# A change to a kernel

A Trainium2 kernel in raw Bass. Each change is traced through the code before it is run; then its result is given, and at the end why.

## The inputs

From the reference program:

~~~python
D_MODEL = 1024
BATCH = 1
SEQ = 512
DEPTH = 1
D_MIX = D_MODEL
ATT_HEADS = 8
ATT_HEAD_DIM = 64
ATT_WIDTH = ATT_HEADS * ATT_HEAD_DIM
DILATED_PATTERNS = ((128, 1), (512, 4), (2048, 16))
Q_BLOCK = 128
ROPE_THETA = 10000.0
GLA_HEADS = 4
GLA_KEY_DIM = 64
GLA_VAL_DIM = 128
GLA_KEY_WIDTH = GLA_HEADS * GLA_KEY_DIM
GLA_VAL_WIDTH = GLA_HEADS * GLA_VAL_DIM
GLA_GATE_RANK = 16
GLA_GATE_NORMALIZER = 16.0
GLA_CHUNK = 64
IN_SPLITS = (ATT_WIDTH, ATT_WIDTH, ATT_WIDTH, GLA_KEY_WIDTH, GLA_KEY_WIDTH,
             GLA_VAL_WIDTH, GLA_VAL_WIDTH, GLA_GATE_RANK)
D_IN = sum(IN_SPLITS)
N_EXPERTS = 32
TOP_K = 4
D_FF = D_MODEL
SWIGLU_LIMIT = 7.0
SWIGLU_ALPHA = 1.702
MOE_BLOCK = 128
NORM_EPS = 1e-6
N_MOD = 6
CHUNK = 64
D_MIX_2 = D_MODEL
D_POOL = D_MIX_2 // 2
POOL_WINDOWS = (2, 4, 8, 16)
N_POOL_GROUPS = len(POOL_WINDOWS)
POOL_GROUP = D_POOL // N_POOL_GROUPS
D_RWKV = D_MIX_2 - D_POOL
RWKV_HEAD = 64
N_RWKV_HEADS = D_RWKV // RWKV_HEAD
DECAY_LORA = 64
def setup_inputs(seed=0):
    out = dict(first_inputs(seed))
    for name, value in second_inputs(seed + 1).items():
        if name != "x":
            out[name + "_2"] = value
    return out
def setup_inputs(seed=0):
    import zlib
    import numpy as np
    out = dict(_drawn_inputs(seed))
    spreads = {}
    factors = {'b_gate_up': 6.79,
     'b_down': 8.0,
     'g_post_ffn': 3.218,
     'pool_scale_2': 3.828,
     'a0_2': 3.377,
     'k_k_2': 7.205,
     'k_a_2': 2.739,
     'gn_gain_2': 3.206,
     'gn_bias_2': 7.855}
    for name, (base, spread) in spreads.items():
        noise = np.random.default_rng([zlib.crc32(name.encode()), seed]).standard_normal(out[name].shape)
        drawn = base * np.exp(spread * noise) if base else spread * noise
        out[name] = __import__('jax').numpy.asarray(drawn.astype(out[name].dtype))
    for name, factor in factors.items():
        out[name] = (out[name] * factor).astype(out[name].dtype)
    return out
~~~

## The kernel

This version passes the check below. Parts that the changes do not touch are left out, as marked.

~~~python
from contextlib import ExitStack
import numpy as np
import concourse.bass as bass
from concourse import mybir
F32 = mybir.dt.float32
F32R = mybir.dt.float32r
I32 = mybir.dt.int32
U32 = mybir.dt.uint32
ALU = mybir.AluOpType
ACT = mybir.ActivationFunctionType
AX = mybir.AxisListType
P = 128
S = 512
NT = S // P
D = 1024
KT = D // P
HA, DA = 8, 64
# ... lines 18 to 22 left out
NE, TOPK = 32, 4
SLOTS = 32
QUARTERS = 4
EXTRA = (S * TOPK) // (SLOTS + 1)
NBLK = NE + EXTRA
PLACES = -(-S // SLOTS)
CODES = NE * PLACES
LINE = 32
ENDS = 2 * P
TABLE = ENDS + NE + LINE
# ... lines 33 to 38 left out
PART = CHUNK // QUARTERS
# ... lines 40 to 97 left out
def count_constant():
    codes, inside = np.arange(CODES), np.arange(P) % SLOTS
    edges = np.arange(PLACES) * SLOTS
    m = np.concatenate([codes, inside, edges]).astype(np.float32)
    return np.ascontiguousarray(np.broadcast_to(m, (P, len(m))))
def token_constant():
    token = np.arange(S, dtype=np.float32).reshape(NT, P).T
    half = (np.arange(P) // SLOTS).astype(np.float32)
    return np.ascontiguousarray(np.concatenate([token, half[:, None]], 1))
def quarter_constant():
    i = np.arange(P)
    return np.ascontiguousarray((i[:, None] // SLOTS == i[None, :] // SLOTS).astype(np.float32))
# ... lines 110 to 115 left out
        self.sem, self.n = sem, 0
    def on(self, eng, open_still=0):
# ... lines 118 to 126 left out
        self.sb = lambda n, s, dt=F32, at=None: (at or ctx).enter_context(nc.sbuf_tensor(n, s, dt))
        self.sem = lambda n: ctx.enter_context(nc.semaphore(n))
# ... lines 129 to 137 left out
        def sem(name):
            own.append(self.nc.alloc_semaphore(name))
            return own[-1]
# ... lines 141 to 146 left out
def persistent(k):
    k.x = k.sb("x", [P, NT, D])
# ... lines 149 to 153 left out
def routing(k, scope):
# ... lines 155 to 161 left out
    k.table = k.sb("table", [1, TABLE], I32, at=scope)
# ... lines 163 to 166 left out
def stage_front(k, front):
    nc, d = k.nc, k.d
    k.gate2 = k.sb("gate2", [P, D], at=front)
    k.mod = k.sb("mod", [P, 4, D], at=front)
# ... lines 171 to 180 left out
    HEAD = D // WB
    ROWS = 4 * D // WB
# ... lines 183 to 187 left out
    with ExitStack() as ctx:
        sb = lambda n, s, dt=F32: k.sb(n, s, dt, at=ctx)
        sem = k.stage_semaphores(ctx)
# ... lines 191 to 195 left out
        gain = sb("gain", [P, D])
        table = sb("rope_table", [P, NT, 2, 2, DA // 2])
# ... lines 198 to 205 left out
        normed = lambda t: k.proj[:, t, D:2 * D]
        turned = lambda q: k.proj[:, q // 2, D_IN - D + q % 2 * S:D_IN - D + (q % 2 + 1) * S]
# ... lines 208 to 300 left out
        with nc.Block() as block:
            @block.sync
            def _(sp):
                sp.dma_start(col[:], d["cols_1"]).then_inc(col_in, 16)
                sp.dma_start(k.x[:], d["x"].rearrange("(t p) n -> p t n", p=P)).then_inc(x_in, 16)
                for n, (kind, j, part) in enumerate(items):
                    if (kind, j) == ("in", 3):
                        sp.dma_start(table[:], d["rope"]).then_inc(rope_in, 16)
# ... lines 309 to 331 left out
            def _(act):
                act.dma_start(k.sq[:], d["square"][:, 0:NSQ, :]).then_inc(sq_in, 16)
                act.wait_ge(mod_zero, 1)
                act.dma_start(flat(k.mod[0:1]), d["b_mod"][:, 2 * D:]).then_inc(bias_in, 16)
# ... lines 336 to 343 left out
                act.activation(rstd[:], sumsq[:], ACT.Sqrt, scale=1.0 / D,
# ... lines 345 to 418 left out
                for t in range(NT):
                    for half in range(2):
                        act.wait_ge(x_turned, 2 * t + half + 1)
                        out = k.proj[:, 2 * half:2 * half + 2, D_IN - D:].rearrange("p a (b s) -> p a b s", b=2)
# ... lines 423 to 452 left out
            def _(pe):
# ... lines 454 to 482 left out
                def project(j, qs=range(KT)):
# ... lines 484 to 486 left out
                    for t in range(NT):
# ... lines 488 to 490 left out
                        for q in qs:
                            if j == 0 and t == 0:
                                pe.wait_ge(hT_ready, q + 1)
                            for a, b in ((0, hi), (0, lo), (1, hi)):
                                mm = pe.matmul(k.bank(4 + t)[:, 0:w], hT[:, a, q, tt], b[:, q, :],
                                               start=(q == 0 and a == 0 and b is hi),
# ... lines 497 to 607 left out
            def _(dve):
# ... lines 609 to 617 left out
                def products(n, a, first):
                    kind, j, part = items[n]
                    arrived(dve, n)
                    for q in range(KT // 2):
                        w = rows_of(n, q)
                        c = silu_c[:, KT // 2 * part + q:KT // 2 * part + q + 1]
                        for side in range(2):
                            at = slice(side * WB // 2, (side + 1) * WB // 2)
                            if part == 0 and q == 0 and first is None:
# ... lines 627 to 633 left out
                    dve.sem_inc(products_done, 1)
                def scale_products(half):
                    for part in range(2):
                        products(items.index(("scale", half, part)), acc[:, half, :], None)
                    dve.sem_inc(scale_ready, 1)
                def row_products(b):
# ... lines 640 to 646 left out
                    dve.sem_inc(row_ready, 1)
# ... lines 648 to 682 left out
                def rotate(t):
                    dve.wait_ge(proj_done, 3 * NT + t + 1)
                    x = k.proj[:, t, 0:2 * S].rearrange("p (h two n) -> p h two n", two=2, n=DA // 2)
                    cs = [table[:, t, :, c, :].unsqueeze(2).broadcast_to([P, 2, HA, DA // 2]) for c in range(2)]
# ... lines 687 to 694 left out
                    dve.sem_inc(rope_done, 1)
# ... lines 696 to 738 left out
def mixers(k, front):
# ... lines 740 to 757 left out
    k.w_out = k.sb("w_out", [P, KT, D], at=front)
    k.w_out_in = k.sem("w_out_in")
    with ExitStack() as ctx:
        sb = lambda n, s, dt=F32: k.sb(n, s, dt, at=ctx)
        sem = k.stage_semaphores(ctx)
# ... lines 763 to 810 left out
        with nc.Block() as block:
            @block.sync
            def _(sp):
# ... lines 814 to 816 left out
                sp.dma_start(d["expert_rows"].rearrange("(b p) n -> p b n", p=SLOTS)[:, NE:, :],
                             zeros[0:SLOTS, :].unsqueeze(1).broadcast_to([SLOTS, EXTRA, D])).then_inc(zeros_out, 16)
# ... lines 819 to 1025 left out
def stage_router(k, front):
    nc, d = k.nc, k.d
    with ExitStack() as ctx:
        sb = lambda n, s, dt=F32: k.sb(n, s, dt, at=ctx)
        sem = k.stage_semaphores(ctx)
        turned = k.catT
        h2 = sb("h2", [P, NT, D])
        scaled = sb("scaled", [P, D])
        junk = sb("router_junk", [P, D])
# ... lines 1035 to 1051 left out
        units = sb("units", [P, NE, PLACES])
# ... lines 1053 to 1068 left out
        y_read = sem("y_read")
# ... lines 1070 to 1083 left out
        with nc.Block() as block:
# ... lines 1085 to 1100 left out
            def _(pe):
# ... lines 1102 to 1110 left out
                def project(t, half):
                    if t >= 2 and half == 0:
                        pe.wait_ge(y_read, t - 1)
# ... lines 1114 to 1177 left out
                pe.wait_ge(y_read, NT)
# ... lines 1179 to 1196 left out
            def _(act):
                def root(part, t):
                    chain(act.activation(rstd[:, part, t:t + 1], sumsq[:, part, t:t + 1], ACT.Sqrt,
                                         scale=1.0 / D, bias=k.eps[:, 0:1]))
# ... lines 1201 to 1206 left out
                def y_norm(t):
# ... lines 1208 to 1211 left out
                    act.sem_inc(y_sumsq, 1)
                def x_norm(t):
# ... lines 1214 to 1217 left out
                    act.sem_inc(x_sumsq, 1)
# ... lines 1219 to 1236 left out
            def _(dve):
                chain = k.dve_chain.on(dve)
                over_c = lambda ap: ap.unsqueeze(1).broadcast_to([P, TOPK, NE])
                def residual(t):
# ... lines 1241 to 1244 left out
                    dve.sem_inc(y_read, 1)
# ... lines 1246 to 1264 left out
                def find_slots(t):
# ... lines 1266 to 1269 left out
                    chain(dve.tensor_tensor(past[:, :, 1:], ranked[:, t, :].unsqueeze(2).broadcast_to(
                        [P, TOPK, PLACES - 1]), edges[:, 1:].unsqueeze(1).broadcast_to(
                        [P, TOPK, PLACES - 1]), ALU.is_ge))
                    chain(dve.tensor_reduce(k.place[:, t, :], past[:, :, 1:], AX.X, ALU.add))
                    dve.scalar_tensor_tensor(k.inside[:, t, :], k.place[:, t, :], -float(SLOTS), ranked[:, t, :],
                                             ALU.mult, ALU.add)
                    chain(dve.scalar_tensor_tensor(code[:, t, :], indexf[:, t, 0:TOPK], float(PLACES),
                                                   k.place[:, t, :], ALU.mult, ALU.add))
                    if t >= 2:
                        dve.wait_ge(slots_ps, t - 1)
                    for c in range(TOPK):
                        dve.tensor_scalar(at_slot[:, t % 2, c, :], insides, k.inside[:, t, c:c + 1], None,
                                          ALU.is_equal)
                        ins = dve.tensor_scalar(at_code[t % 2][:, c, :], codes, code[:, t, c:c + 1],
                                                token[:, t:t + 1], ALU.is_equal, ALU.mult)
                    ins.then_inc(onehots_ready, 1)
                dve.wait_ge(o_root, 1)
                chain(dve.reciprocal(k.o_sums[:], k.o_sums[:]))
                for t in range(NT):
                    o = k.cat[:, t, :].rearrange("p (h n) -> p h n", h=HG)
                    scale = k.o_sums[:, t * HG:(t + 1) * HG].unsqueeze(2).broadcast_to([P, HG, DV])
                    dve.tensor_tensor(o, o, scale, ALU.mult).then_inc(cat_ready, 1)
                dve.wait_ge(x_in, 16)
                residual(0)
                make_h2(0)
                residual(1)
                make_h2(1)
                residual(2)
                make_h2(2)
                dve.wait_ge(const_in, 64)
                choose(0)
                residual(3)
                choose(1)
                make_h2(3)
                find_slots(0)
                choose(2)
                find_slots(1)
                choose(3)
                find_slots(2)
                find_slots(3)
                dve.memset(ones[:], 1.0)
                dve.wait_ge(total_ps, 1)
                total = total_bank[:, 0:NE]
                chain(dve.tensor_tensor(units[:], total.unsqueeze(2).broadcast_to([P, NE, PLACES]),
                                        edges.unsqueeze(1).broadcast_to([P, NE, PLACES]), ALU.is_gt))
                chain(dve.tensor_reduce(cnt[:, 0, :], units[:], AX.X, ALU.add))
                chain(dve.tensor_scalar(cnt[:, 0, :], cnt[:, 0, :], 1.0, None, ALU.max))
                chain(dve.tensor_tensor_scan(cnt[:, 1, :], ones[:], cnt[:, 0, :], 0.0, ALU.mult, ALU.add))
                dve.tensor_tensor(k.base[:], cnt[:, 1, :], cnt[:, 0, :], ALU.subtract)
                chain(dve.tensor_tensor(cmp[:, 0, :], cnt[:, 1, :], token[:, 0:1].broadcast_to([P, NE]),
                                        ALU.is_le))
                dve.tensor_reduce(col[:, 0:1], cmp[:, 0, :], AX.X, ALU.add)
                chain(dve.tensor_tensor(cmp[:, 1, :], cmp[:, 0, :], cnt[:, 0, :], ALU.mult))
                chain(dve.tensor_reduce(col[:, 2:3], cmp[:, 1, :], AX.X, ALU.add))
                dve.tensor_scalar(col[:, 0:1], col[:, 0:1], float(NE - 1), None, ALU.min)
                chain(dve.tensor_tensor(col[:, 3:4], token[:, 0:1], col[:, 2:3], ALU.subtract))
                dve.tensor_scalar(unit_lane[:], insides, col[:, 0:1], None, ALU.is_equal)
                chain(dve.tensor_scalar(col[:, 3:4], col[:, 3:4], float(PLACES - 1), None, ALU.min))
                dve.scalar_tensor_tensor(col[:, 1:2], col[:, 0:1], float(PLACES), col[:, 3:4], ALU.mult, ALU.add
                                         ).then_inc(plan_ready, 1)
                dve.tensor_scalar(k.table[:, ENDS:ENDS + NE], cnt[0:1, 1, :], -1.0, None, ALU.add)
                dve.tensor_copy(k.table[:, TABLE - 1:TABLE], cnt[0:1, 1, NE - 1:NE])
                dve.tensor_scalar(k.table[:, TABLE - 2:TABLE - 1], cnt[0:1, 1, NE - 1:NE], -1.0, None, ALU.add)
                dve.wait_ge(slots_ps, NT)
                dve.tensor_scalar(k.slots[:], k.bank(2)[:, 0:CODES], float(QUARTERS), token[:, NT:NT + 1], ALU.mult,
                                  ALU.add)
                dve.wait_ge(plan_ps, 1)
                dve.tensor_copy(k.lane[:], k.bank(5)[:, 2 * P:3 * P])
                dve.tensor_copy(k.table[:, 0:2 * P], k.bank(5)[0:1, 0:2 * P])
BY_DVE = (0, 1, 3, 4, 6, 8, 9, 11)
BY_ACT = (2, 5, 7, 10)
BLOCKS = STAGED // 2
def stage_experts(k):
    nc, d = k.nc, k.d
    with ExitStack() as ctx:
        sb = lambda n, s, dt=F32: k.sb(n, s, dt, at=ctx)
        sem = k.stage_semaphores(ctx)
        staging = sb("staging", [P, STAGED * CHUNK])
        ring = sb("ring", [P, RING, CHUNK - PART])
        bias = sb("bias", [P, 2, PART], F32R)
# ... lines 1350 to 1355 stand in the diff
        glu = sb("glu", [P, GLU])
        hT = sb("hiddenT", [P, 2, P])
        y = sb("y_rows", [P, D // QUARTERS])
        gsum = sb("gsum", [P, LINE])
        raw_bias = ring[:, RING - 1, 0:PART]
        hidden = glu
        raw_in = k.raw_in
        bias_in = sem("bias_in")
        bias_set = sem("bias_set")
        bias_high = sem("bias_high")
        bias_ready = sem("bias_ready")
        quarter_in = sem("quarter_in")
        pick_ready = sem("pick_ready")
        pick_used = sem("pick_used")
# ... lines 1370 to 1375 stand in the diff
        dve_filled = sem("dve_filled")
        act_filled = sem("act_filled")
        chunk_done = sem("chunk_done")
        lin_ready = sem("lin_ready")
        glu_ready = sem("glu_ready")
        hidden_ready = sem("hidden_ready")
# ... lines 1382 to 1390 stand in the diff
        def units_on(eng):
            return eng.value_load(k.table[0:1, TABLE - 1:TABLE], min_val=NE, max_val=NBLK)
        def expert_on(eng, i):
            return eng.value_load(k.table[0:1, bass.ds(i, 1)], min_val=0, max_val=NE - 1)
        def after(eng, sem, n):
            if not isinstance(n, int) or n > 0:
                eng.wait_ge(sem, n)
        def staged(i, e, c, first, size):
            if isinstance(i, int) and i == 0 and c < EARLY:
                return k.early_slab(c)[:, first:first + size]
            at = (e * (CHUNKS // 2) + c // 2) % BLOCKS
            if isinstance(at, int):
                at = (2 * at + c % 2) * CHUNK + first
                return staging[:, at:at + size]
            return staging[:, bass.ds(at * (2 * CHUNK) + (c % 2 * CHUNK + first), size)]
        def own_slot(m):
            return staging[:, m * CHUNK:(m + 1) * CHUNK]
        def filled(eng, i, pos):
            if pos in BY_ACT:
                eng.wait_ge(act_filled, i * len(BY_ACT) + (BY_ACT.index(pos) + 1))
            else:
                eng.wait_ge(dve_filled, i * len(BY_DVE) + (BY_DVE.index(pos) + 1))
        def store_of(n):
            return d["expert_rows"][bass.ds(n, SLOTS), :].rearrange("r (c n) -> c r n", c=QUARTERS)
        with nc.Block() as block:
            @block.sync
            def _(sp):
                up = lambda e, q: d["w_gate_up"][(e * KT + q) * P:(e * KT + q + 1) * P, :]
                down = lambda e, m: d["w_down"][(e * 4 + m) * P:(e * 4 + m + 1) * P, :]
                def free(c, last):
                    if c < KT:
                        sp.wait_ge(chunk_done, last * CHUNKS + (c + 1))
                    else:
                        sp.wait_ge(chunk_done, last * CHUNKS + (CHUNKS + c + 1))
                def arrived(m):
                    sp.wait_ge(raw_in[m % STAGED], 16 * (m // STAGED + 1))
                    sp.sem_inc(chunk_in, 1)
                for c in range(QUARTERS):
                    sp.dma_start(raw_bias[c * NE:(c + 1) * NE, :], d["b_gate_up"][:, c * PART:(c + 1) * PART]
                                 ).then_inc(bias_in, 16)
                sp.dma_start(quarter[:], d["quarters"]).then_inc(quarter_in, 16)
                for m in range(EARLY - AHEAD):
                    arrived(m)
                for m in range(EARLY, NE * CHUNKS):
                    e, c = m // CHUNKS, m % CHUNKS
                    old = m - STAGED
                    if old >= 0:
                        if old % CHUNKS == 0 or old == 0:
                            of = old // CHUNKS
                            last = sp.value_load(k.table[0:1, ENDS + of:ENDS + of + 1], min_val=0, max_val=NBLK - 1)
                        free(old % CHUNKS, last)
                    sp.dma_start(staging[:, m % STAGED * CHUNK:(m % STAGED + 1) * CHUNK],
                                 up(e, c) if c < KT else down(e, c - KT)).then_inc(raw_in[m % STAGED], 16)
# ... lines 1444 to 1486 stand in the diff
                    mm.then_inc(rows_ps, 1)
                def add_bias(i):
                    pe.wait_ge(pick_ready, i + 1)
                    first = not (isinstance(i, int) and i == 0)
                    if first:
                        pe.wait_ge(lin_ready, i)
                        pe.wait_ge(glu_ready, i)
                    for part in range(2):
                        mm = pe.matmul(k.bank(0), pick[:], bias[:, part, :], start=first and part == 0,
                                       stop=not first and part == 1, skip_group_check=True)
                    mm.then_inc(pick_used, 1)
                def up(i, e, qs=range(KT)):
                    first = isinstance(i, int) and i == 0
                    for q in qs:
                        if q == 0:
                            pe.wait_ge(rowsT_ready, i + 1)
                        filled(pe, i, q)
                        row = slice(q // 2 * SLOTS, (q // 2 + 1) * SLOTS)
                        for c in range(QUARTERS):
                            w = ring[:, q % RING, (c - 1) * PART:c * PART] if c else staged(i, e, q, 0, PART)
                            mm = pe.matmul(k.bank(0)[c * SLOTS:(c + 1) * SLOTS, :], rowsT[:, q % 2, row], w,
                                           start=first and q == 0, stop=not first and q == KT - 1,
                                           skip_group_check=True)
                        mm.then_inc(chunk_done, 1)
                def turn_hidden(i):
                    pe.wait_ge(hidden_ready, i + 1)
                    after(pe, hT_ready, i)
                    for b in range(2):
                        mm = pe.transpose(k.bank(2)[:, b * P:(b + 1) * P], hidden[:, b * P:(b + 1) * P], ident)
                    mm.then_inc(turned_ps, 1)
                def down(n, i, e):
                    for m in range(4):
                        if m == 0:
                            pe.wait_ge(hT_ready, n + 1)
                            after(pe, y_read, n)
                        filled(pe, i, KT + m)
                        for b in range(2):
                            for c in range(QUARTERS):
                                w = (ring[:, (KT + m) % RING, (c - 1) * PART + b * GLU:(c - 1) * PART + (b + 1) * GLU] if c
                                     else staged(i, e, KT + m, b * GLU, GLU))
                                mm = pe.matmul(k.bank(4)[c * SLOTS:(c + 1) * SLOTS, 0:GLU],
                                               hT[:, b, m * SLOTS:(m + 1) * SLOTS], w,
                                               start=(m == 0 and b == 0), stop=(m == 3 and b == 1))
                        mm.then_inc(chunk_done, 1)
                turn_rows(0, y)
                up(0, 0, range(0, KT // 2))
                turn_rows(1)
                up(0, 0, range(KT // 2, KT))
                pe.wait_ge(bias_ready, 1)
                add_bias(0)
                pe.wait_ge(chunk_done, KT)
                pe.sem_inc(chunk_done, CHUNKS - KT)
                pe.wait_ge(settled, EARLY)
                turn_hidden(0)
                turn_rows(2)
                add_bias(1)
                with pe.Fori(1, units) as i:
                    up(i, expert_on(pe, i))
                    down(i - 1, i, expert_on(pe, i - 1))
                    turn_hidden(i)
                    turn_rows(i + 2)
                    add_bias(i + 1)
                end = pe.value_load(k.table[0:1, TABLE - 2:TABLE - 1], min_val=NE - 1, max_val=NBLK - 1)
                pe.wait_ge(chunk_done, units * CHUNKS)
                pe.sem_inc(chunk_done, KT)
                down(end, units, NE - 1)
            @block.scalar
            def _(act):
                units = units_on(act)
                def fill(i, e, pos):
                    act.wait_ge(chunk_in, e * CHUNKS + (pos + 1))
                    after(act, chunk_done, i * CHUNKS + (pos - RING + 1))
                    act.activation(ring[:, pos % RING, :], staged(i, e, pos, PART, CHUNK - PART), ACT.Copy
                                   ).then_inc(act_filled, 1)
                def gate(i):
                    act.wait_ge(lin_ready, i + 1)
                    after(act, turned_ps, i)
                    act.activation(glu[:], k.bank(0)[:, 0:GLU], ACT.Silu, scale=ALPHA).then_inc(glu_ready, 1)
                def hidden_turned(i):
                    act.wait_ge(turned_ps, i + 1)
                    act.wait_ge(chunk_done, i * CHUNKS + CHUNKS)
                    act.activation(hT[:].rearrange("p b n -> p (b n)"), k.bank(2)[:, 0:2 * P], ACT.Copy,
                                   scale=1.0 / ALPHA).then_inc(hT_ready, 1)
                def rows_turned(i, done):
                    act.wait_ge(rows_ps, i + 1)
                    after(act, chunk_done, done)
                    act.activation(rowsT[:].rearrange("p b n -> p (b n)"), k.bank(6)[:, 0:2 * P], ACT.Copy
# ... lines 1574 to 1582 stand in the diff
                act.activation(bias[:, 0, :], raw_bias, ACT.Copy).then_inc(bias_high, 1)
                fill(0, 0, 5)
                for m in (1, 3, 5):
                    act.wait_ge(chunk_done, m + 1)
                    act.activation(own_slot(m), k.early_slab(m), ACT.Copy).then_inc(settled, 1)
                fill(0, 0, 7)
                act.wait_ge(act_filled, 3)
                act.sem_inc(act_filled, 1)
                gate(0)
                rows_turned(1, KT)
                act.wait_ge(settled, EARLY)
                fill(1, expert_on(act, 1), 2)
                hidden_turned(0)
                with act.Fori(1, units) as i:
                    e = expert_on(act, i)
                    fill(i, e, 5)
                    fill(i, e, 7)
                    fill(i, expert_on(act, i - 1), 10)
                    gate(i)
# ... lines 1602 to 1607 stand in the diff
                fill(units, NE - 1, 10)
                act.wait_ge(gate_diff, 1)
# ... lines 1610 to 1615 stand in the diff
                units = units_on(dve)
                def fill(i, e, pos):
                    dve.wait_ge(chunk_in, e * CHUNKS + (pos + 1))
                    after(dve, chunk_done, i * CHUNKS + (pos - RING + 1))
                    dve.tensor_copy(ring[:, pos % RING, :], staged(i, e, pos, PART, CHUNK - PART)).then_inc(dve_filled, 1)
                def linear(i):
                    dve.wait_ge(chunk_done, i * CHUNKS + KT)
                    if isinstance(i, int):
                        dve.wait_ge(pick_used, 1)
                    else:
                        dve.wait_ge(hidden_ready, i)
                    dve.tensor_scalar(lin[:], k.bank(0)[:, GLU:PART], LIMIT + 1.0, 1.0 - LIMIT,
                                      ALU.min, ALU.max).then_inc(lin_ready, 1)
                def finish_hidden(i):
                    dve.wait_ge(glu_ready, i + 1)
                    dve.wait_ge(lin_ready, i + 1)
                    dve.scalar_tensor_tensor(hidden[:], glu[:], GLU_MAX, lin[:], ALU.min, ALU.mult
                                             ).then_inc(hidden_ready, 1)
                def pick_expert(i):
                    after(dve, pick_used, i)
                    dve.tensor_scalar(pick[:], quarter[:], k.lane[:, bass.ds(i, 1)], None, ALU.mult
                                      ).then_inc(pick_ready, 1)
                fill(0, 0, 0)
                fill(0, 0, 1)
                dve.wait_ge(bias_in, 64)
                dve.tensor_scalar(raw_bias[:, GLU:], raw_bias[:, GLU:], 1.0, None, ALU.add).then_inc(bias_set, 1)
                dve.wait_ge(quarter_in, 16)
                pick_expert(0)
                dve.wait_ge(bias_high, 1)
                dve.tensor_tensor(bias[:, 1, :], raw_bias, bias[:, 0, :].bitcast(F32), ALU.subtract
                                  ).then_inc(bias_ready, 1)
                dve.wait_ge(bias_ready, 1)
                fill(0, 0, 3)
                fill(0, 0, 4)
                for m in (0, 2, 4):
                    dve.wait_ge(chunk_done, m + 1)
                    dve.tensor_copy(own_slot(m), k.early_slab(m)).then_inc(settled, 1)
                fill(0, 0, 6)
                pick_expert(1)
                dve.wait_ge(dve_filled, 5)
                dve.sem_inc(dve_filled, 3)
                linear(0)
                finish_hidden(0)
                e = expert_on(dve, 1)
                dve.wait_ge(settled, EARLY)
                fill(1, e, 0)
                fill(1, e, 1)
                with dve.Fori(1, units) as i:
                    e = expert_on(dve, i)
                    fill(i, e, 3)
                    fill(i, e, 4)
                    pick_expert(i + 1)
                    fill(i, e, 6)
                    e_before = expert_on(dve, i - 1)
                    fill(i, e_before, 8)
                    fill(i, e_before, 9)
                    linear(i)
                    fill(i, e_before, 11)
                    finish_hidden(i)
                    e_next = expert_on(dve, i + 1)
                    fill(i + 1, e_next, 0)
                    fill(i + 1, e_next, 1)
                dve.wait_ge(dve_filled, units * len(BY_DVE) + 2)
                dve.sem_inc(dve_filled, 3)
                for pos in (8, 9, 11):
                    fill(units, NE - 1, pos)
                dve.tensor_tensor(k.gates[:], k.top[:, :, 0:TOPK], k.top[:, :, 0:1].broadcast_to([P, NT, TOPK]),
                                  ALU.subtract).then_inc(gate_diff, 1)
                choices = NT * TOPK
                onehot = k.onehot[:].rearrange("p t c e -> p (t c) e")
                spare = (NE - 1) * CHUNKS - 1
                scratch = staging[:, spare % STAGED * CHUNK:spare % STAGED * CHUNK + choices * NE]
                starts = scratch.rearrange("p (a e) -> p a e", e=NE)
                first = gsum[:, 0:choices]
                dve.wait_ge(chunk_done, units * CHUNKS)
                chain(dve.tensor_tensor(starts, onehot, k.base[:].unsqueeze(1).broadcast_to([P, choices, NE]),
                                        ALU.mult))
                chain(dve.tensor_reduce(first, starts, AX.X, ALU.add))
                chain(dve.tensor_tensor(first, first, flat(k.place[:]), ALU.add))
                chain(dve.scalar_tensor_tensor(flat(k.dest[:]), first, float(SLOTS), flat(k.inside[:]), ALU.mult,
# ... lines 1696 to 1720 left out
def stage_second(k):
# ... lines 1722 to 1741 left out
    at = lambda f, size: spent[:, f * (S + 1):f * (S + 1) + size]
    choices = [mixer[:, 2 * t:2 * t + 2].rearrange("p a (b n) -> p (a b) n", b=2) for t in range(NT - 1)]
    choices.append(at(K_F - 4, TOPK * D).rearrange("p (c n) -> p c n", c=TOPK))
    b_down = at(V_F, D)[0:3 * NE, :]
    gate_split = at(G_A, NT * 3 * NE).rearrange("p (t m e) -> p t m e", t=NT, m=3)
    diag = at(V_F + 3, 2 * NT * P).rearrange("p (m n) -> p m n", n=P)
    with ExitStack() as ctx:
        sb = lambda n, s, dt=F32: k.sb(n, s, dt, at=ctx)
        sem = k.stage_semaphores(ctx)
# ... lines 1751 to 1824 left out
        with nc.Block() as block:
# ... lines 1826 to 1850 left out
            def _(pe):
                def low_rank(i, j, rows):
                    pe.matmul(side_bank(i), w_lora[rows, j * P:(j + 1) * P], z2[rows, LR_F, 1:S + 1],
# ... lines 1854 to 1941 left out
            def _(act):
                chain = k.act_chain.on(act)
                def acc_norm(t):
# ... lines 1945 to 1947 left out
                    act.activation(acc_rstd[:, t:t + 1], acc_sumsq[:, t:t + 1], ACT.Sqrt, scale=1.0 / D,
                                   bias=k.eps[:, 0:1]).then_inc(acc_root, 1)
                def x_norm(t):
# ... lines 1951 to 1953 left out
                    act.activation(rstd[:, t:t + 1], sumsq[:, t:t + 1], ACT.Sqrt, scale=1.0 / D,
# ... lines 1955 to 1966 left out
                def sigmoid(out, i, c, done):
                    act.wait_ge(side_ps, i + 1)
                    act.activation(out, side_bank(i), ACT.Sigmoid, bias=k.cols[:, c:c + 1]).then_inc(done, 1)
# ... lines 1970 to 2039 left out
            def _(pool):
                chain = k.pool_chain.on(pool)
                for t in range(NT):
                    for c in range(TOPK):
                        pool.indirect_dma_start(
                            out=choices[t][:, c, :], out_offset=None, in_=d["expert_rows"],
                            in_offset=bass.IndirectOffsetOnAxis(ap=k.dest[:, t, c:c + 1], axis=0)
# ... lines 2047 to 2214 left out
def stage_rwkv(k):
# ... lines 2216 to 2219 left out
    with ExitStack() as ctx:
        sb = lambda n, s, dt=F32: k.sb(n, s, dt, at=ctx)
        sem = k.stage_semaphores(ctx)
# ... lines 2223 to 2228 left out
        w_first = sb("w_out_2_first", [P, 4, D])
# ... lines 2230 to 2237 left out
        at = lambda f: spent[:, f * (S + 1):f * (S + 1) + 4 * S]
# ... lines 2239 to 2248 left out
        gain = spare[:, 0:D]
        normed = spare[:, D:2 * D].rearrange("p (a n) -> p a n", a=2)
        final = product[:].rearrange("p (a t) h n -> p a (t h n)", a=2)
        yb = k.beta
        junk = k.alpha[:].rearrange("p c j n -> p (c j n)")[:, 0:D]
# ... lines 2254 to 2256 left out
        kappa_of = lambda rows, j, c: k.kappa[rows, j, chunk(c)]
        rho_of = lambda rows, j, c: k.rho[rows, j, chunk(c)]
        beta_of = lambda rows, j, c: k.beta[rows, j, chunk(c)]
        alpha_of = lambda rows, j, c: k.alpha[rows, c, j, :]
# ... lines 2261 to 2303 left out
        y_read = sem("rwkv_y_read")
# ... lines 2305 to 2320 left out
        with nc.Block() as block:
# ... lines 2322 to 2334 left out
            def _(pe):
# ... lines 2336 to 2364 left out
                def gather(t):
                    for m in range(4):
                        for half in range(2):
                            for side in range(2):
                                mm = pe.matmul(k.bank(2 * t + half)[halves[side], (4 + m) * CH:(5 + m) * CH],
                                               solveT[halves[half], t, m, side, :],
                                               p[halves[half], t, side, m, :], start=True, stop=True)
                    mm.then_inc(x_ps, 1)
                def by_chunk(out, left, right, t):
                    for h in range(HR):
                        for rows in halves:
                            mm = pe.matmul(out[rows, h * CH:(h + 1) * CH], left[rows, t, h, :], right(rows, t, h),
# ... lines 2377 to 2384 left out
                for t in range(NT):
# ... lines 2386 to 2403 left out
                    spread(2, product[:, 2 * (t % 2)],
                           lambda rows, m, half: heads(k.v_tok[:, t, :])[rows, head(m, half), :])
                    alpha_by_half(t)
                    pe.wait_ge(dve_read, 4 * t + 3)
                    by_chunk(k.bank(6), product[:, 2 * (t % 2) + 1:2 * (t % 2) + 2],
                             lambda rows, _, h: k.v_tok[rows, t, h * CH:(h + 1) * CH], 0).then_inc(prod_ps, 1)
# ... lines 2410 to 2416 left out
                for s in range(NL):
                    for t in range(NT):
# ... lines 2419 to 2421 left out
                        spread(t, level[:, t], lambda rows, m, half: solve[rows, t, m, half, :]).then_inc(p_ps, 1)
                    for t in range(NT):
                        pe.wait_ge(p_ready, NT * s + t + 1)
                        if s < NL - 1:
                            gather(t)
                        else:
                            for m in range(4):
                                for side in range(2):
                                    at = (2 * m + side) * CH
                                    for rows in halves:
                                        mm = pe.matmul(k.bank(2 * t)[rows, at:at + CH], p[rows, t, side, m, :],
                                                       solveT[rows, t, m, side, :], start=True, stop=True)
# ... lines 2434 to 2448 left out
                for t in range(NT):
                    pe.wait_ge(solved_low, t + 1)
                    pe.wait_ge(solved_high, t + 1)
                    for h in range(HR):
                        for rows in halves:
                            mm = pe.matmul(pairs(k.pp[t][rows, h * P:(h + 1) * P]), out_sa[rows, t, h, :],
                                           solved[rows, t, :, h, :], start=True, stop=True)
# ... lines 2456 to 2470 left out
                def outer(c, left, right, start, stop):
                    rows = halves[c % 2]
                    for h in range(HR):
                        mm = pe.matmul(k.bank(4 + c % 2)[halves[h % 2], h // 2 * CH:(h // 2 + 1) * CH],
                                       left[rows, c // 2, h * CH:(h + 1) * CH], right(rows, h),
# ... lines 2476 to 2478 left out
                def with_v(c):
                    outer(c, kappa_tok, lambda rows, h: k.v_tok[rows, c // 2, h * CH:(h + 1) * CH], True, False)
                def first_half(g, units):
                    t, n = g // 2, g % 2
                    for q in units:
# ... lines 2484 to 2491 left out
                for c in range(NCH):
# ... lines 2493 to 2497 left out
                    if c:
                        pe.wait_ge(y_read, c)
# ... lines 2500 to 2509 left out
                    outer(c, beta_tok, lambda rows, h: sa[rows, h * CH:(h + 1) * CH], False, True
# ... lines 2511 to 2532 left out
                pe.wait_ge(y_read, NCH)
# ... lines 2534 to 2537 left out
            def _(act):
# ... lines 2539 to 2584 left out
                for t in range(NT):
                    act.wait_ge(sum_ready, t + 1)
                    chain(act.activation(junk, k.x[:, t, :], ACT.Square, accum_out=sumsq[:, t:t + 1]))
                    act.activation(rstd[:, t:t + 1], sumsq[:, t:t + 1], ACT.Sqrt, scale=1.0 / D,
                                   bias=k.eps[:, 0:1]).then_inc(final_root, 1)
            @block.vector
            def _(dve):
# ... lines 2592 to 2647 left out
                def centre(t):
                    yt = heads(y_v[:, t, :])
                    dve.wait_ge(y_read, 2 * t + 2)
# ... lines 2651 to 2674 left out
                for c in range(NCH):
                    t, rows = c // 2, halves[c % 2]
                    dve.wait_ge(sa_ps, c + 1)
                    dve.tensor_tensor(by_parity(heads(sa[rows, :])), two_banks(0)[rows],
                                      by_parity(solved[rows, t, 0]), ALU.add).then_inc(sa_ready, 1)
# ... lines 2680 to 2685 left out
                    y = by_parity(heads(y_v[rows, t, :]))
                    dve.tensor_tensor(y, y, two_banks(1)[rows], ALU.add).then_inc(y_read, 1)
# ... lines 2688 to 2711 left out
def build(nc, dram):
    with ExitStack() as ctx:
# ... lines 2714 to 2724 left out
        k.gate2 = k.sb("gate2_back", [P, D])
# ... lines 2726 to 2731 left out
def packed_first_columns(a):
    parts = [a["c"], np.asarray(a["b_mod"]).reshape(-1)[0:2 * D], a["g_pre_mix"]]
    return np.ascontiguousarray(np.concatenate([np.asarray(v).reshape(-1, P) for v in parts]).T)
def kernel(**inputs):
# ... lines 2736 to 2738 left out
    arrays = {
# ... lines 2740 to 2742 left out
        "w_gate_up": a["w_gate_up"][0].reshape(NE, KT, P, QUARTERS, GLU, 2).transpose(
            0, 1, 2, 3, 5, 4).reshape(NE * KT * P, CHUNK),
        "w_down": a["w_down"][0].reshape(NE, 4, 2, P, QUARTERS, GLU).transpose(0, 1, 3, 4, 2, 5).reshape(
            NE * 4 * P, CHUNK),
        "b_gate_up": a["b_gate_up"][0].reshape(NE, QUARTERS, GLU, 2).transpose(0, 1, 3, 2).reshape(NE, QUARTERS * PART),
# ... lines 2748 to 2769 left out
    dram["out"] = nc.dram_tensor("out", [S, D], F32, kind="ExternalOutput").ap()
    dram["h2"] = nc.dram_tensor("h2_rows", [S, D], F32, kind="Internal").ap()
    dram["expert_rows"] = nc.dram_tensor("expert_rows", [NBLK * SLOTS, D], F32, kind="Internal").ap()
    dram["gate2"] = nc.dram_tensor("gate2_row", [1, D], F32, kind="Internal").ap()
    build(nc, dram)
    result = run_bass_kernel_spmd(nc, [sent], core_ids=[0])
    return result.results[0]["out"].reshape(1, S, D)
~~~

## The check

Each version is built for the chip and then run in the instruction-level simulator with its race detector on. The run must end, and the outputs must be finite and agree with the reference within bounds. A version can fail by a data race, a semaphore race, a deadlock, NaN or inf, wrong values, a read of memory that it has not written, or a refusal by the build. The simulator fills memory that was never written with NaN and refuses most reads of bytes that still belong to an earlier tile.

## Change 1, to the kernel above

~~~diff
--- before.py
+++ after.py
@@ -1350,6 +1350,7 @@
         quarter = sb("quarter", [P, P])
         pick = sb("pick", [P, P], F32R)
         slot = sb("slot", [P, LINE], I32)
+        landing = sb("rows_landing", [P, D // QUARTERS])
         rows = sb("rows", [P, D // QUARTERS])
         rowsT = sb("rowsT", [P, 2, P])
         lin = sb("lin", [P, GLU])
@@ -1370,6 +1371,9 @@
         slot_ready = sem("slot_ready")
         slot_seen = sem("slot_seen")
         rows_in = sem("rows_in")
+        rows_here = sem("rows_here")
+        rows_free = sem("rows_free")
+        rows_moved = sem("rows_moved")
         rows_ps = sem("rows_ps")
         rowsT_ready = sem("rowsT_ready")
         chunk_in = sem("chunk_in")
@@ -1382,9 +1386,8 @@
         turned_ps = sem("hidden_turned_ps")
         hT_ready = sem("hiddenT_ready")
         y_read = sem("expert_y_read")
+        y_seen = sem("expert_y_seen")
         y_out = sem("expert_y_out")
-        y_free = sem("expert_y_free")
-        last_out = sem("expert_last_out")
         settled = sem("early_settled")
         gate_diff = sem("gate_diff")
         gate_exp = sem("gate_exp")
@@ -1444,43 +1447,44 @@
                     arrived(m - AHEAD)
                 for m in range(NE * CHUNKS - AHEAD, NE * CHUNKS):
                     arrived(m)
-                end = sp.value_load(k.table[0:1, TABLE - 2:TABLE - 1], min_val=NE - 1, max_val=NBLK - 1)
-                sp.wait_ge(y_read, end + 1)
-                sp.dma_start(store_of(end * SLOTS), y[:]).then_inc(last_out, 16)
-                sp.wait_ge(last_out, 16)
             @block.gpsimd
             def _(pool):
                 units = units_on(pool)
                 by_quarter = d["h2"].rearrange("t (c n) -> (t c) n", c=QUARTERS)
-                def gather(i, out=rows, at=0):
+                def gather(i, out, at):
                     code = pool.value_load(k.table[0:1, bass.ds(i + P, 1)], min_val=0, max_val=CODES - 1)
-                    if out is rows:
-                        after(pool, rows_in, 16 * i)
-                        after(pool, rows_ps, i)
                     pool.tensor_copy(slot[:, at:at + 1], k.slots[:, bass.ds(code, 1)]).then_inc(slot_ready, 1)
                     pool.wait_ge(slot_ready, i + 1)
                     pool.sem_inc(slot_seen, 1)
                     pool.indirect_dma_start(
                         out=out[:], out_offset=None, in_=by_quarter,
                         in_offset=bass.IndirectOffsetOnAxis(ap=slot[:, at:at + 1], axis=0)).then_inc(rows_in, 16)
-                def store_rows(n):
-                    pool.wait_ge(y_read, n)
-                    pool.dma_start(store_of(n * SLOTS - SLOTS), y[:]).then_inc(y_out, 16)
-                    pool.wait_ge(y_out, 16 * n)
-                    pool.sem_inc(y_free, 1)
+                def move_rows(i):
+                    pool.wait_ge(rows_in, 16 * i + 16)
+                    pool.wait_ge(rows_ps, i)
+                    pool.sem_inc(rows_free, 1)
+                    pool.tensor_copy(rows[:], landing[:]).then_inc(rows_here, 1)
+                    pool.wait_ge(rows_here, i + 1)
+                    pool.sem_inc(rows_moved, 1)
                 gather(0, y, 1)
-                gather(1)
-                gather(2)
+                gather(1, rows, 2)
+                gather(2, landing, 0)
+                pool.wait_ge(rows_in, 16)
+                pool.sem_inc(rows_here, 1)
+                pool.wait_ge(rows_in, 32)
+                pool.sem_inc(rows_here, 1)
+                move_rows(2)
+                gather(3, landing, 0)
                 with pool.Fori(1, units) as i:
-                    gather(i + 2)
-                    store_rows(i)
-                pool.wait_ge(rows_in, 16 * units + 32)
+                    move_rows(i + 2)
+                    gather(i + 3, landing, 0)
+                pool.wait_ge(rows_in, 16 * units + 48)
             @block.tensor
             def _(pe):
                 units = units_on(pe)
                 ident = k.sq[:, IDENT, :]
                 def turn_rows(i, src=rows):
-                    pe.wait_ge(rows_in, 16 * i + 16)
+                    pe.wait_ge(rows_here, i + 1)
                     after(pe, rowsT_ready, i)
                     for b in range(2):
                         mm = pe.transpose(k.bank(6)[:, b * P:(b + 1) * P], src[:, b * P:(b + 1) * P], ident)
@@ -1574,9 +1578,13 @@
                                    ).then_inc(rowsT_ready, 1)
                 def read_y(n, done):
                     act.wait_ge(chunk_done, done)
-                    act.wait_ge(y_free, n + 1)
+                    act.wait_ge(y_out, 16 * n + 16)
                     act.activation(y[:], k.bank(4)[:, 0:GLU], ACT.Copy).then_inc(y_read, 1)
-                act.sem_inc(y_free, 1)
+                def store_y(n):
+                    act.wait_ge(y_read, n + 1)
+                    act.sem_inc(y_seen, 1)
+                    act.dma_start(store_of(n * SLOTS), y[:]).then_inc(y_out, 16)
+                act.sem_inc(y_out, 16)
                 rows_turned(0, 0)
                 fill(0, 0, 2)
                 act.wait_ge(bias_set, 1)
@@ -1602,6 +1610,7 @@
                     rows_turned(i + 1, i * CHUNKS + KT)
                     fill(i + 1, expert_on(act, i + 1), 2)
                     read_y(i - 1, i * CHUNKS + CHUNKS)
+                    store_y(i - 1)
                     hidden_turned(i)
                 act.wait_ge(act_filled, units * len(BY_ACT) + 1)
                 act.sem_inc(act_filled, 2)
@@ -1610,6 +1619,8 @@
                 act.activation(k.gates[:], k.gates[:], ACT.Exp).then_inc(gate_exp, 1)
                 end = act.value_load(k.table[0:1, TABLE - 2:TABLE - 1], min_val=NE - 1, max_val=NBLK - 1)
                 read_y(end, units * CHUNKS + CHUNKS)
+                store_y(end)
+                act.wait_ge(y_out, 16 * units + 16)
             @block.vector
             def _(dve):
                 chain = k.dve_chain.on(dve)
~~~

### Trace

1. The diff, hunk by hunk.
 - It adds the SBUF buffer `landing`, [P, 256] fp32, 1 KiB per partition.
 - It adds semaphores `rows_here`, `rows_free`, `rows_moved` and `y_seen`. It drops `y_free` and `last_out`.
 - The sync engine loses the final store of `y`.
 - `gather` takes an explicit target and slot column, and loses `after(pool, rows_in, 16 * i)` and `after(pool, rows_ps, i)`. `store_rows` goes and `move_rows` is added. The prologue, loop and final count on GpSimd change.
 - `turn_rows` waits on `rows_here` instead of `rows_in`.
 - `read_y` waits on `y_out`, and the new `store_y` issues the store from the scalar queue. The loop and tail gain `store_y` and a final `y_out` wait.

2. `landing` costs 1 KiB. `STAGED`, `RING` and `CHUNK` have left-out definitions, so no total can be formed. Its bytes are first written by `gather(2, landing, 0)`, and `move_rows(2)` reads them after `pool.wait_ge(rows_in, 16 * i + 16)`, that is 48. Three gathers give exactly 48, so all three must have landed. The copy is fp32 SBUF to SBUF on GpSimd, which is legal.

3. Slot columns. Gathers 0, 1 and 2 use columns 1, 2 and 0 of `slot`, which has `LINE` = 32 columns. Column 0 is rewritten by gather 3, after the 48 wait of `move_rows(2)`. In the loop with i = 1, `move_rows(3)` waits for 64 before `gather(4, landing, 0)`. `slot_ready` is waited at i + 1 after each copy, in order. No column is overwritten while its gather reads it.

4. Steady state of `landing` and `rows`. At i = 40, `move_rows(42)` waits `rows_in` 688 (gathers 0 to 42) and `rows_ps` 42 (transposes 0 to 41 finished), then copies and waits `rows_here` 43. `gather(43)` follows, so the copy has finished reading `landing`. PE's `turn_rows(42)` waits `rows_here` 43. Both buffers are ordered in both directions, and in the loop only one gather is in flight.

5. Last trip and bounds. The last i is units - 1, which issues gather units + 2. There are then units + 3 gathers, 16 * units + 48 increments, equal to the final wait. `NBLK` is 32 + 2048 // 33 = 94, so the largest index is 96 and `i + P` is 224, inside the 256 entries filled by the copy of `k.bank(5)[0:1, 0:2 * P]`. For lanes past the last unit, `col` is capped at `NE - 1` and `PLACES - 1`, with code at most 511. Nothing is out of bounds.

6. Can the engines wait in a circle? PE turns blocks 0 and 1 on `rows_here` 1 and 2, which GpSimd posts with `sem_inc` before `move_rows(2)`. That move needs `rows_ps` 2, which those two turns give. Then `turn_rows(2)` needs `rows_here` 3. Later trips repeat this one block on: `turn_rows(i + 2)` needs `move_rows(i + 2)`, which needs only turns up to i + 1. No cycle.

7. The `y` path. `act.sem_inc(y_out, 16)` gives 16, so `read_y(0)` passes its wait of 16. `store_y(0)` waits `y_read` 1 and adds 16 on completion; `read_y(1)` waits 32. Only one store is in flight, so each multiple of 16 names one source. With units = 40, `end` is 39: `read_y(39)` waits 640, `store_y(39)` brings 656, and the last wait is 16 * 40 + 16 = 656. The store follows `y_read`, whose increment is attached to the ACTIVATE, so it is a completion.
 The row offset is `(i - 1) * SLOTS`, equal to the old `n * SLOTS - SLOTS`. The removed sync store is covered by `store_y(end)`. A scalar-queue store is legal, with SBUF source and DRAM target. The first write of `y` by ScalarE comes after `chunk_done`, hence after PE has read gather 0's rows.

8. The prologue's use of `rows_in`. The lines are `gather(0, y, 1)`, `gather(1, rows, 2)`, `gather(2, landing, 0)`, then `pool.wait_ge(rows_in, 16)`, `pool.sem_inc(rows_here, 1)`, `pool.wait_ge(rows_in, 32)`, `pool.sem_inc(rows_here, 1)`. Which gather does 16 denote?
 Formerly gather 1 was preceded by `after(pool, rows_in, 16)` and gather 2 by 32, so at most one gather was in flight on the semaphore. Those lines are deleted. Between the issues there is now only `pool.wait_ge(slot_ready, i + 1)`, which concerns the index copy and not the DMA.

9. Three gathers therefore add to `rows_in` together before the first wait. The Trainium skill's DMA page states that each of 16 engines posts its own +1, and that with two DMAs in flight on one semaphore a wait for the earlier multiple can pass before the earlier DMA has landed. It also says the shared queue does not order completions. So 16 can be, for example, 13 from gather 0, two from gather 1 and one from gather 2. The wait for 32 can likewise include increments of gather 2.

10. Does another line close that? PE's `turn_rows(0, y)` relies on `rows_here` 1 alone, and `turn_rows(1)` on `rows_here` 2. Both are posted after the ambiguous waits. The unambiguous 48 wait comes only in `move_rows(2)`, after both `rows_here` increments that release PE, so it does not stand before those reads. Nothing closes it. The values may come right if the gathers finish in order, but the wait itself can be met by different increments.

11. `rows_here` for comparison: two sequencer increments, then copies each awaited at i + 1 before the next. Its values are single-sourced. `rows_free`, `rows_moved` and `y_seen` are never waited on in the printed lines and can hurt nothing.

12. Weighing. The first fault met is the `rows_in` wait for 16 with three gathers outstanding, and the wait for 32 repeats it. A consequent race on `y` or `rows` between gather and PE is second to it. Space for 1 KiB stays unsummed. The forecast is that the detector reports a semaphore race on `rows_in`; the remaining chance of a pass rests on it treating one queue's completions as ordered.

Verdict before the run: it fails with a semaphore race (chance of passing: 21 in 100).

### Result

The version failed with a semaphore race.

~~~text
SemaphoreRace: Pool (I-6406) waits for semaphore $131 rows_in >= 16, which can be met by Pool (I-6366) (incremented it to 16) and also by Pool (I-6404) (incremented it to 48): on hardware the wait may pass after either.
~~~

## Trying a fix

Steps 8 and 9 found it: I-6406 is the wait for `rows_in` 16, I-6366 fits gather 0 and I-6404 gather 2, which reached 48. Each prologue wait must precede the next gather's issue, so that only one gather is outstanding; the wait for 32 needs this too.

~~~diff
--- before.py
+++ after.py
@@ -1468,10 +1468,10 @@
                     pool.sem_inc(rows_moved, 1)
                 gather(0, y, 1)
-                gather(1, rows, 2)
-                gather(2, landing, 0)
                 pool.wait_ge(rows_in, 16)
                 pool.sem_inc(rows_here, 1)
+                gather(1, rows, 2)
                 pool.wait_ge(rows_in, 32)
                 pool.sem_inc(rows_here, 1)
+                gather(2, landing, 0)
                 move_rows(2)
                 gather(3, landing, 0)
~~~

Gather 1 is issued after the wait for 16 and gather 2 after the wait for 32, so each later increment is ordered after the wait that leaves it out. Counts, buffers and the 48 wait stay as they were, and the moved waits depend on DMA completions alone. What remains is a hidden second fault: `y_out`, raised by `act.sem_inc(y_out, 16)` before its first DMA. It does not look likely to fail. Chance of passing: 79 in 100.

The patched version passed the check.

The pass confirms the cause and shows `y_out` hiding no second fault under this check; the patched version was not run on a chip. The patch cures the fault but adds more order than needed: "must precede the next gather's issue" is too strong, since a semaphore per gather would also do. It gives up the overlap of gathers 0 to 2; the loop's early gather stays. Neither moved wait was tested alone.

## Why change 1 failed

The deciding rule is in the message and in the Trainium skill's DMA page: two DMAs in flight on one semaphore can meet the earlier multiple before the earlier transfer has landed. A chip could thus transpose stale `y` or `rows`; not run there. In the passing kernel the deleted `after(pool, rows_in, 16 * i)` kept at most one gather in flight.

The trace in hindsight. The forecast was right, by the right cause. Steps 8 and 9 decided it, and step 10 showed that no later line closes it. The result settles the doubt in step 12 whether the checker takes one queue's completions as ordered: for these increments of one semaphore it does not. Step 2 left the space total open because the constants are not printed; the failing version was built far enough to be simulated, so space did not stop it. The patched version passed with the counts of steps 5 and 7 unchanged.

To carry over. When a change lets several DMAs be in flight at once, check every wait on their shared semaphore for a value below what the DMAs that may be in flight by then will bring it to. Unless the increments that the wait leaves out are ordered after those it counts, such a value names no particular transfer.
